# A change to a kernel

A Trainium2 kernel in raw Bass. Each change is traced through the code before it is run; then its result is given, and at the end why.

## The inputs

From the reference program:

~~~python
D_MODEL = 1024
BATCH = 1
SEQ = 512
DEPTH = 2
EXPAND = 2
D_INNER = EXPAND * D_MODEL
HEAD_DIM = 64
ROPE_THETA = 500000.0
ROPE_DIM = HEAD_DIM // 4
BLOCK = 128
EPS = 1e-6
DA_WIDTH = D_INNER // 2
DA_VDIM = 2 * HEAD_DIM
DA_HEADS = DA_WIDTH // DA_VDIM
HG_WIDTH = D_INNER - DA_WIDTH
HG_EXPAND = 128
HG_HEADS = HG_WIDTH // HG_EXPAND
HG_CHUNK = 64
SW_HEADS = D_INNER // HEAD_DIM
SW_KV_HEADS = SW_HEADS // 8
SW_WINDOW = 128
N_EVEN = (DEPTH + 1) // 2
N_ODD = DEPTH // 2
EVEN_SIZES = (DA_WIDTH, DA_WIDTH, DA_WIDTH, DA_WIDTH,
              HG_WIDTH, HG_WIDTH, HG_WIDTH, HG_WIDTH, HG_WIDTH)
ODD_SIZES = (D_INNER, SW_KV_HEADS * HEAD_DIM, SW_KV_HEADS * HEAD_DIM, D_INNER)
EVEN_IN = sum(EVEN_SIZES)
ODD_IN = sum(ODD_SIZES)
kernel_name = "hybrid_diffattn_hgrn2_swa_encoder"
_drawn_inputs = setup_inputs
def setup_inputs(seed: int = 0) -> dict:
    key = jax.random.key(seed)
    ks = jax.random.split(key, 16)
    f32 = jnp.float32
    nrm = lambda k, shp, sc: jax.random.normal(k, shp, f32) * sc
    return {
        "x": nrm(ks[0], (BATCH, SEQ, D_MODEL), 1.0),
        "norm_even": 1.0 + nrm(ks[1], (N_EVEN, D_MODEL), 0.02),
        "w_in_even": nrm(ks[2], (N_EVEN, D_MODEL, EVEN_IN), D_MODEL ** -0.5),
        "lambda_qk": nrm(ks[3], (N_EVEN, 4, HEAD_DIM), 0.1),
        "subln_w": 1.0 + nrm(ks[4], (N_EVEN, DA_VDIM), 0.02),
        "hgrn_norm_w": 1.0 + nrm(ks[5], (N_EVEN, HG_EXPAND), 0.02),
        "hgrn_lb_logits": nrm(ks[6], (2, N_EVEN, HG_WIDTH), 0.5),
        "w_out_even": nrm(ks[7], (N_EVEN, D_INNER, D_MODEL), D_INNER ** -0.5),
        "norm_odd": 1.0 + nrm(ks[8], (N_ODD, D_MODEL), 0.02),
        "w_in_odd": nrm(ks[9], (N_ODD, D_MODEL, ODD_IN), D_MODEL ** -0.5),
        "sink_logits": nrm(ks[10], (N_ODD, SW_HEADS), 0.5),
        "w_out_odd": nrm(ks[11], (N_ODD, D_INNER, D_MODEL), D_INNER ** -0.5),
        "final_norm": 1.0 + nrm(ks[12], (D_MODEL,), 0.02),
    }
def setup_inputs(seed=0):
    import zlib
    import numpy as np
    out = dict(_drawn_inputs(seed))
    spreads = {}
    factors = {'norm_even': 3.165,
     'lambda_qk': 8.0,
     'subln_w': 8.0,
     'hgrn_norm_w': 6.455,
     'norm_odd': 8.0,
     'sink_logits': 8.0,
     'final_norm': 2.893}
    for name, (base, spread) in spreads.items():
        noise = np.random.default_rng([zlib.crc32(name.encode()), seed]).standard_normal(out[name].shape)
        drawn = base * np.exp(spread * noise) if base else spread * noise
        out[name] = __import__('jax').numpy.asarray(drawn.astype(out[name].dtype))
    for name, factor in factors.items():
        out[name] = (out[name] * factor).astype(out[name].dtype)
    return out
~~~

## The kernel

This version passes the check below. Parts that the changes do not touch are left out, as marked.

~~~python
from contextlib import ExitStack
import numpy as np
import concourse.bass as bass
from concourse import mybir
ALU = mybir.AluOpType
ACT = mybir.ActivationFunctionType
AX_X = mybir.AxisListType.X
F32 = mybir.dt.float32
F32R = mybir.dt.float32r
BF16 = mybir.dt.bfloat16
U8 = mybir.dt.uint8
P = 128
SEQ = 512
DM = 1024
KT = DM // P
DI = 2 * DM
HD = 64
ROPE = HD // 4
NC = SEQ // P
HEADS = 8
# ... lines 21 to 25 left out
SCALE = HD ** -0.5
LAM_INIT = 0.8 - 0.6 * 1.0
EPS = 1e-6
MASKED = -1e30
EXP_LOG = "natural_log_exp_and_others"
DMA = 16
SWAP = list(range(ROPE // 2, ROPE)) + list(range(ROPE // 2)) + list(range(ROPE, 32))
class Count:
    def __init__(self, sem, per=0, lead=0, unit=1):
        self.sem, self.per, self.lead, self.unit = sem, per, lead, unit
    def at(self, h, n):
        return self.unit * (self.lead + self.per * h + n)
    def due(self, h, n):
        return not isinstance(self.at(h, n), int) or self.at(h, n) > 0
# ... lines 40 to 44 left out
        self.full = Count(ctx.enter_context(nc.semaphore(f"{name}_full")), per, lead)
        self.free = Count(ctx.enter_context(nc.semaphore(f"{name}_free")), per, lead)
# ... lines 47 to 51 left out
    return pe.matmul(out, lo, moving_hi, start=False, stop=stop)
class Root:
    def __init__(self, nc, ctx, name, xT, ones, eps, squares, rstd):
        sem = lambda s: Count(ctx.enter_context(nc.semaphore(f"{name}_{s}")))
# ... lines 56 to 63 left out
    def add(self, dve, k):
# ... lines 65 to 78 left out
        act.activation(self.rstd, self.rstd, ACT.Exp, scale=-0.5).then_inc(self.rooted.sem, 1)
class Unscaled:
    def __init__(self, nc, ctx, name, xT, w, hH, hL):
        sem = lambda s: Count(ctx.enter_context(nc.semaphore(f"{name}_{s}")))
# ... lines 83 to 113 left out
def even_layer(nc, w_raw, w_hi, w_lo, wn, rstd, xT, eye, ones, rope, eps, x, w_in, w_out, norm, lam, subln, hgw,
               rope_d, levels_d, eye_d, w_in_next, norm_next, over):
    with ExitStack() as ctx:
        sb = lambda name, shape, dt=F32: ctx.enter_context(nc.sbuf_tensor(name, shape, dt))
        sem = lambda name, *a, **k: Count(ctx.enter_context(nc.semaphore(name)), *a, **k)
# ... lines 119 to 126 left out
        probs = sb("probs", [P, 2, SEQ])
# ... lines 128 to 132 left out
        small = sb("small", [P, 64])
        gf, gb = sb("gf", [P, NC, LP]), sb("gb", [P, NC, LP])
        lf = sb("lf", [P, SEQ])
        keys = sb("keys", [P, 2, SEQ])
        query = sb("query", [P, SEQ])
# ... lines 138 to 148 left out
        row_max, neg_max = small[:, 0:8], small[:, 8:16]
        row_sum, weight = small[:, 16:24], small[:, 24:32]
# ... lines 151 to 159 left out
        S = [Bank(nc, ctx, "score0", 10, 0), Bank(nc, ctx, "score1", 9, 0)]
        O, W = Bank(nc, ctx, "out", 6, -4), Bank(nc, ctx, "wide", 4, -3)
        T = Bank(nc, ctx, "turn", 8, 0)
# ... lines 163 to 165 left out
        landed = sem("constants_landed", unit=DMA)
# ... lines 167 to 170 left out
        ready = sem("constants_ready")
# ... lines 172 to 181 left out
        peak, neg_peak = sem("row_max", 8), sem("neg_row_max", 4)
# ... lines 183 to 238 left out
        def _(sp):
            sp.dma_start(eye[:], eye_d).then_inc(x_landed[0].sem, DMA)
            sp.dma_start(wn[:, 0], norm).then_inc(norm_landed.sem, DMA)
            def load_x(i):
                for a in range(2):
                    part = x[2 * a * P:2 * (a + 1) * P, i * SEQ:(i + 1) * SEQ].rearrange("(t p) d -> p t d", p=P)
# ... lines 245 to 330 left out
        def _(pe):
# ... lines 332 to 579 left out
        def _(act):
# ... lines 581 to 642 left out
            def key(h, d):
                act.wait_ge(log_key.sem, log_key.at(h, d + 1))
                act.activation(soft[:, d], keys[:, d], ACT.Exp).then_inc(key_exp.sem, 1)
            def soft_max(h, t):
                act.wait_ge(neg_peak.sem, neg_peak.at(h, t + 1))
                if mixing.due(h, 4 * t):
                    act.wait_ge(mixing.sem, mixing.at(h, 4 * t))
                for c in range(2):
                    i = 2 * t + c
                    act.activation(probs[:, c], S[c][:], ACT.Exp, bias=neg_max[:, i:i + 1], scale=SCALE,
                                   accum_out=row_sum[:, i:i + 1]).then_inc(S[c].free.sem, 1)
            def weigh_second(h, t):
                act.wait_ge(mixing.sem, mixing.at(h, 4 * t + 2))
                act.activation(probs[:, 1], probs[:, 1], ACT.Copy,
                               scale=weight[:, 2 * t + 1:2 * t + 2]).then_inc(mixing.sem, 1)
# ... lines 658 to 671 left out
            def far_decays(h):
# ... lines 673 to 675 left out
                act.activation(total[:, 0], gf[:, :, P], ACT.Exp).then_inc(far_exp.sem, 1)
                act.activation(total[:, 1], gb[:, :, P], ACT.Exp).then_inc(far_exp.sem, 1)
                act.wait_ge(key_both.sem, key_both.at(h, 1))
                act.activation(chunked(soft[:, 0, 0:3 * P]), gf[:, 1:NC, 1:LP], ACT.Exp).then_inc(far_exp.sem, 1)
                act.wait_ge(far_diff.sem, far_diff.at(h, 2))
                act.activation(decay[:, 1, 0:3 * P], decay[:, 1, 0:3 * P], ACT.Exp).then_inc(far_exp.sem, 1)
                if S[0].full.due(h, 0):
                    act.wait_ge(S[0].full.sem, S[0].full.at(h, 0))
                act.activation(scaled[:, 0, 1, 0:3 * P], decay[:, 0, 0:3 * P], ACT.Exp).then_inc(far_exp.sem, 1)
                act.wait_ge(shifted.sem, shifted.at(h, 2))
                act.activation(scaled[:, 1, 1, 0:3 * P], keys[:, 1, P:4 * P], ACT.Exp).then_inc(far_exp.sem, 1)
# ... lines 687 to 698 left out
            def near_decays(h, i):
# ... lines 700 to 704 left out
                act.activation(scaled[:, i % 2], buf(i)[:, :, :], ACT.Exp).then_inc(near_exp.sem, 1)
# ... lines 706 to 723 left out
            for t, into in enumerate((decay, soft, turned, probs)):
                for i in range(2):
                    act.wait_ge(x_landed[i].sem, x_landed[i].at(0, 2 if i else 3))
                act.activation(into[:, :, :].rearrange("p a t -> p (a t)"), x_tiles[t // 2][:, t % 2, :], ACT.Square,
                               accum_out=x_squares[:, t:t + 1]).then_inc(rms.squared.sem, 1)
# ... lines 729 to 732 left out
            act.activation(lam_e, lam_e, ACT.Exp).then_inc(lam_steps.sem, 1)
# ... lines 734 to 847 left out
        def _(dve):
            dve.sem_inc(O.free.sem, 1)
            dve.sem_inc(W.free.sem, 1)
            for at, value in ((ones, 1.0), (eps, EPS), (gf[:, :, 0:1], 0.0), (gb[:, :, 0:1], 0.0)):
                dve.memset(at, value).then_inc(ready.sem, 1)
            dve.wait_ge(ready.sem, ready.at(0, 1))
            dve.tensor_copy(ones_r[:], ones).then_inc(ready.sem, 1)
# ... lines 855 to 857 left out
            def scale(h, n, into):
                bank, use = bank_of(n)
                dve.wait_ge(bank.full.sem, bank.full.at(h, use))
                dve.tensor_tensor(into, bank[:], x_rstd[:], ALU.mult).then_inc(bank.free.sem, 1)
# ... lines 862 to 865 left out
            def scale_rope():
                dve.wait_ge(rope_landed.sem, rope_landed.at(0, 1))
                dve.wait_ge(rms.rooted.sem, rms.rooted.at(0, 1))
                for i in range(2):
                    dve.tensor_tensor(rope[:, i], rope[:, i], x_rstd[:], ALU.mult).then_inc(rope_scaled.sem, 1)
                dve.wait_ge(rope_scaled.sem, rope_scaled.at(0, 2))
            def first_lambda():
                dve.wait_ge(landed.sem, landed.at(0, 5))
                pairs = yn[:, 0:4 * HD].rearrange("p (a c d) -> p a c d", a=2, c=2)
                prod = yn[:, 4 * HD:6 * HD].rearrange("p (a d) -> p a d", a=2)
                dve.tensor_tensor(prod, pairs[:, :, 0, :], pairs[:, :, 1, :], ALU.mult).then_inc(lam_steps.sem, 1)
                dve.wait_ge(lam_steps.sem, lam_steps.at(0, 1))
                dve.tensor_reduce(lam_e, prod, AX_X, ALU.add).then_inc(lam_steps.sem, 1)
            def last_lambda():
                dve.tensor_copy(level_mask[:], mask_raw).then_inc(ready.sem, 1)
# ... lines 881 to 883 left out
                dve.tensor_scalar(lam_t, lam_t, LAM_INIT, None, ALU.add).then_inc(lam_steps.sem, 1)
                dve.wait_ge(lam_steps.sem, lam_steps.at(0, 5))
                dve.wait_ge(ready.sem, ready.at(0, 6))
            def gates(h, d):
# ... lines 888 to 894 left out
                dve.tensor_tensor(keys[:, d], lf[:], keys[:, d], ALU.subtract).then_inc(log_key.sem, 1)
                for c in range(NC):
                    dve.tensor_tensor_scan(g[:, c, 1:LP], ones, lf[:, c * P:(c + 1) * P], 0.0, ALU.mult,
                                           ALU.add).then_inc(summed.sem, 1)
            def maxima(h, t):
                if neg_peak.due(h, t):
                    dve.wait_ge(neg_peak.sem, neg_peak.at(h, t))
                for c in range(2):
                    i = 2 * t + c
                    dve.wait_ge(S[c].full.sem, S[c].full.at(h, t + 1))
                    dve.tensor_reduce(row_max[:, i:i + 1], S[c][:], AX_X, ALU.max).then_inc(peak.sem, 1)
                dve.wait_ge(peak.sem, peak.at(h, 2 * t + 2))
                dve.tensor_scalar(neg_max[:, 2 * t:2 * t + 2], row_max[:, 2 * t:2 * t + 2], -SCALE, None,
                                  ALU.mult).then_inc(neg_peak.sem, 1)
# ... lines 909 to 911 left out
            def weigh(h, t):
# ... lines 913 to 917 left out
                dve.reciprocal(weight[:, 2 * t:2 * t + 2], row_sum[:, 2 * t:2 * t + 2]).then_inc(mixing.sem, 1)
                dve.wait_ge(mixing.sem, mixing.at(h, 4 * t + 1))
                dve.tensor_tensor(b, b, lam_t, ALU.mult).then_inc(mixing.sem, 1)
            def mixes(h, t):
# ... lines 922 to 925 left out
                dve.scalar_tensor_tensor(out=mix[:], in0=probs[:, 0], scalar=weight[:, 2 * t:2 * t + 1],
                                         in1=probs[:, 1], op0=ALU.mult, op1=ALU.subtract).then_inc(mixing.sem, 1)
            def add_out(h, js):
                for j in js:
# ... lines 930 to 933 left out
                    dve.tensor_tensor(xT[:, j], xT[:, j], bank[:], ALU.add).then_inc(bank.free.sem, 1)
            def normalize(h, m):
# ... lines 936 to 939 left out
                dve.scalar_tensor_tensor(out=yn[:], in0=O[:], scalar=w[:, 0:1], in1=rstd[:], op0=ALU.mult,
                                         op1=ALU.mult).then_inc(O.free.sem, 1)
            def gate_and_split(h, m):
# ... lines 943 to 946 left out
                dve.scalar_tensor_tensor(out=yn[:], in0=yn[:], scalar=factor, in1=gate[:], op0=ALU.mult,
                                         op1=ALU.mult).then_inc(count.sem, 1)
# ... lines 949 to 958 left out
            def rotate(h, n):
# ... lines 960 to 964 left out
                dve.tensor_tensor(turned[:, 0], bank[:], rope[:, 0], ALU.mult).then_inc(roped.sem, 1)
                dve.stream_shuffle(turned[:, 1], bank[:], SWAP).then_inc(bank.free.sem, 1)
                dve.wait_ge(bank.free.sem, bank.free.at(h, use))
                dve.tensor_tensor(turned[:, 1], turned[:, 1], rope[:, 1], ALU.mult).then_inc(roped.sem, 1)
                dve.wait_ge(roped.sem, roped.at(h, i + 2))
                dve.tensor_tensor(turned[:, 0], turned[:, 0], turned[:, 1], ALU.add).then_inc(roped.sem, 1)
# ... lines 971 to 978 left out
            def shift_keys(h):
# ... lines 980 to 983 left out
                dve.tensor_tensor(chunked(keys[:, 1]), chunked(keys[:, 1]), gb[:, :, 0:P],
                                  ALU.add).then_inc(shifted.sem, 1)
            def far_differences(h):
# ... lines 987 to 992 left out
                dve.tensor_tensor(chunked(decay[:, 0, 0:3 * P]), edge(gf), chunked(keys[:, 0, 0:3 * P]),
                                  ALU.add).then_inc(far_diff.sem, 1)
            def both_keys(h):
# ... lines 996 to 998 left out
                dve.tensor_tensor(key_sum, soft[:, 0], soft[:, 1], ALU.add).then_inc(key_both.sem, 1)
            def place_diagonal(h):
# ... lines 1001 to 1003 left out
                dve.tensor_tensor(att_diag, chunked(S[0][:]), eye[:].unsqueeze(1).broadcast_to([P, NC, P]),
                                  ALU.mult).then_inc(S[0].free.sem, 1)
            def far_scale(h):
# ... lines 1007 to 1010 left out
                mul = lambda out, a, b: dve.tensor_tensor(out, a, b, ALU.mult).then_inc(far_scaled.sem, 1)
                by = lambda out, a, s: dve.tensor_scalar(out, a, s, None, ALU.mult).then_inc(far_scaled.sem, 1)
# ... lines 1013 to 1021 left out
            def near_differences(h, i):
# ... lines 1023 to 1032 left out
                dve.tensor_tensor(key_left, mid_f, key_f, ALU.add).then_inc(near_diff.sem, 1)
# ... lines 1034 to 1036 left out
            def near_scale(h, i):
                dve.wait_ge(near_exp.sem, near_exp.at(h, i + 1))
                dve.tensor_tensor(scaled[:, i % 2, 1], query[:], scaled[:, i % 2, 1],
                                  ALU.mult).then_inc(near_scaled.sem, 1)
# ... lines 1041 to 1045 left out
            def low_out(h, m):
                dve.wait_ge(o_high.sem, o_high.at(h, m + 1))
                hi, lo = (last_hi[:, m], last_lo[m]) if final(h) else (o_hi[:, m], o_lo[:, m])
# ... lines 1049 to 1054 left out
            def place_level(h, i):
# ... lines 1056 to 1060 left out
                dve.sem_inc(place_go.sem, 1)
# ... lines 1062 to 1238 left out
            for j in range(1, KT):
                add_out(HEADS, [j])
                over.raw.split_low(dve, j - 1)
            over.raw.split_low(dve, KT - 1)
            for j in range(1, KT):
                rms_next.add(dve, j)
def odd_layer(nc, w_raw, w_hi, w_lo, rstd, xT, eye, rope, eps, w_in, w_out, norm_out, sink_d, band_d, out, over):
    with ExitStack() as ctx:
        sb = lambda name, shape, dt=F32: ctx.enter_context(nc.sbuf_tensor(name, shape, dt))
        sem = lambda name, *a, **k: Count(ctx.enter_context(nc.semaphore(name)), *a, **k)
        SLOTS = 4
        hH, hL = over.hH, over.hL
        w_raw = w_raw + [sb("w_raw3", [P, KT, P])]
        w_hi, w_lo = w_hi + [sb("w_hi3", [P, KT, P], F32R)], w_lo + [sb("w_lo3", [P, KT, P], F32R)]
# ... lines 1253 to 1259 left out
        probs = sb("probs2", [P, 2, 2, 3 * P])
# ... lines 1261 to 1265 left out
        vt = sb("vt2", [P, SEQ])
        turned = sb("turned2", [P, 2, SEQ])
        soft = sb("soft2", [P, 2, SEQ])
# ... lines 1269 to 1280 stand in the diff
        T = [Bank(nc, ctx, f"odd_turn{a}", 8, a) for a in range(2)]
        O, W = Bank(nc, ctx, "odd_out", 4), Bank(nc, ctx, "odd_wide", 6, -5)
        ready, landed = sem("odd_constants_ready"), sem("odd_constants_landed", unit=DMA)
        w_in_sem = over.w_landed
        load_go = sem("odd_load_go")
# ... lines 1286 to 1292 stand in the diff
        rope_scaled = sem("rope_scaled")
        sink_shift, sink_exp = sem("sink_shifted", 2), sem("sink_exp", 2)
        weighed = sem("weighed", 4)
        probs_high = [sem(f"turned_probs_high{a}", 8) for a in range(2)]
# ... lines 1297 to 1308 left out
        final_landed, stores = sem("final_norm_landed", unit=DMA), sem("stored", unit=DMA)
# ... lines 1310 to 1333 left out
        def window(t):
            lo, hi = max(0, t - 1), min(NC - 1, t + 1)
            return lo, hi - lo + 1
        def tile_use(half, t):
            return NC * half + t + 1
# ... lines 1339 to 1342 left out
        def _(sp):
            def load(h, n):
                if n != 1:
                    sp.wait_ge(w_low.sem, w_low.at(h, n - SLOTS))
                sp.sem_inc(load_go.sem, 1)
# ... lines 1348 to 1350 left out
                else:
                    col = (KT * P, gates + KT * P, P, gates + P)[(n - 1) % 4] + (h + (n - 1) // 4) * P
                s = slot(n)
                sp.dma_start(w_raw[s][:], w_cols[:, :, bass.ds(col, P)]).then_inc(w_in_sem[s].sem, DMA)
            def load_out(h, m):
                if o_low.due(h, m - 1):
                    sp.wait_ge(o_low.sem, o_low.at(h, m - 1))
                sp.sem_inc(load_go.sem, 1)
                row = m * DM + h * P
                sp.dma_start(o_raw[:, m], w_out[bass.ds(row, P), :]).then_inc(o_in[m].sem, DMA)
            def load_last(m):
# ... lines 1362 to 1364 left out
                sp.dma_start(w_raw[s][:, :, :].rearrange("p k c -> p (k c)"),
                             w_out[row:row + P, :]).then_inc(w_in_sem[s].sem, DMA)
            def move_q(h, half, roped_to):
                sp.wait_ge(roped.sem, roped.at(h, roped_to))
                for c in range(2):
                    for i in range(2):
                        sp.dma_start(qs[HD * i:HD * i + HD, half, c, :].bitcast(F32),
                                     parts[HD * c:HD * c + HD, i, :].bitcast(F32)).then_inc(q_moved.sem, DMA)
            def move_k(g, roped_to):
                sp.wait_ge(roped.sem, roped.at(0, roped_to))
                for c in range(2):
                    to = ks[:, (2 * g + c) * 2 * SEQ:(2 * g + c + 1) * 2 * SEQ].rearrange("p (i t) -> p i t", i=2)
                    for i in range(2):
                        sp.dma_start(to[HD * i:HD * i + HD].bitcast(F32),
# ... lines 1379 to 1385 stand in the diff
            load(0, 3)
            move_k(1, 0)
            def iteration(h, zeroth, last):
                for n in (4,) if zeroth else (3, 4):
# ... lines 1390 to 1395 left out
                sp.sem_inc(load_go.sem, 1)
                move_q(h, 1, 5)
                if not last:
# ... lines 1399 to 1402 left out
                    sp.wait_ge(S[1].full.sem, S[1].full.at(h, tile_use(0, 3)))
                    sp.sem_inc(load_go.sem, 1)
# ... lines 1405 to 1409 left out
            sp.dma_start(w_final, norm_out.broadcast_to([P, DM])).then_inc(final_landed.sem, DMA)
            for t, scalar_n, vector_n in ((0, 0, 2), (1, 1, 3)):
# ... lines 1412 to 1414 left out
                sp.dma_start(out[t * P:(t + 1) * P, :], rows[t]).then_inc(stores.sem, DMA)
            for t, i, kept, n in ((2, 0, kept_scalar, 2), (2, 1, kept_vector, 4), (3, 1, kept_vector, 5)):
                sp.wait_ge(kept.sem, kept.at(0, n))
                sp.dma_start(out[t * P:(t + 1) * P, i * SEQ:(i + 1) * SEQ],
                             rows[t][:, i * SEQ:(i + 1) * SEQ]).then_inc(stores.sem, DMA)
            sp.wait_ge(stores.sem, stores.at(0, 6))
        @block.tensor
        def _(pe):
            def proj(h, n, first=0, end=KT):
# ... lines 1424 to 1432 left out
                for k in range(first, end):
                    mm = split_product(pe, bank[:], w_hi[s][:, k], w_lo[s][:, k], hH[:, k], hL[:, k],
                                       k == 0, k == KT - 1)
                if end == KT:
                    mm.then_inc(bank.full.sem, through(h, n))
            def scores(h, half, t):
                lo, n = window(t)
                if t == 0:
                    pe.wait_ge(q_moved.sem, q_moved.at(h, 4 * half))
                for a in range(2):
                    if S[a].free.due(h, tile_use(half, t) - 1):
                        pe.wait_ge(S[a].free.sem, S[a].free.at(h, tile_use(half, t) - 1))
# ... lines 1445 to 1461 stand in the diff
                        mm = pe.transpose(T[a][:, j * P:(j + 1) * P], probs[:, t % 2, a, j * P:(j + 1) * P], eye[:])
                    mm.then_inc(T[a].full.sem, 1)
            def values(h, half, t, group):
                lo, n = window(t)
                if t % 2 == 0 and O.free.due(h, 2 * half + t // 2):
                    pe.wait_ge(O.free.sem, O.free.at(h, 2 * half + t // 2))
                for a in range(2):
                    pe.wait_ge(T[a].free.sem, T[a].free.at(h, tile_use(half, t)))
                at = O[:, (t % 2) * 2 * P:(t % 2 + 1) * 2 * P]
                for j in range(n):
                    value = v[:, lo + j, 2 * half + group].rearrange("p i f -> p (i f)")
                    for part in range(2):
                        mm = pe.matmul(at, value, probsT[:, part, j].rearrange("p a q -> p (a q)"),
                                       start=j == 0 and part == 0, stop=j == n - 1 and part == 1)
                if t % 2 == 1:
                    mm.then_inc(O.full.sem, 1)
            def turn_weight(h_before, before, use):
# ... lines 1479 to 1481 left out
                for t in range(NC):
                    mm = pe.transpose(W[:, t * P:(t + 1) * P], spread[:, 2 * t:2 * t + 2].rearrange("p a f -> p (a f)"),
                                      eye[:])
# ... lines 1485 to 1494 left out
            def turn_values(g):
# ... lines 1496 to 1498 left out
                for c in range(NC):
                    mm = pe.transpose(T[0][:, c * P:(c + 1) * P], vt[:, c * P:(c + 1) * P], eye[:])
                mm.then_inc(v_turned.sem, 1)
            def first_head():
                proj(0, -3)
                turn_values(0)
                proj(0, -2)
# ... lines 1506 to 1512 stand in the diff
                pe.wait_ge(v_kept.sem, v_kept.at(0, 2))
                turns(0, 0, 0)
                scores(0, 0, 1)
# ... lines 1516 to 1604 left out
            def last_values(t):
                lo, n = window(t)
                if t == 2:
                    pe.wait_ge(PB[1].free.sem, PB[1].free.at(HEADS - 1, 1))
                for a in range(2):
                    pe.wait_ge(T[a].free.sem, T[a].free.at(HEADS - 1, tile_use(1, t)))
# ... lines 1611 to 1625 left out
            def turn_back(t, i):
                bank, use = ROWS[t, i]
                pe.wait_ge(bank.free.sem, bank.free.at(HEADS - 1, use - 1))
                for k in range(4):
                    added_bank, added_use = ADDED[t // 2, i][k // 2]
                    pe.wait_ge(added_bank.free.sem, added_bank.free.at(HEADS - 1, added_use))
                    mm = pe.transpose(bank[:, k * P:(k + 1) * P], xT[:, 4 * i + k, t * P:(t + 1) * P], eye[:])
# ... lines 1633 to 1687 left out
        def _(act):
# ... lines 1689 to 1695 left out
            def high_out(h, m):
                act.wait_ge(o_in[m].sem, o_in[m].at(h, 1))
                act.wait_ge(W.full.sem, W.full.at(h, 6))
# ... lines 1699 to 1711 stand in the diff
                    act.wait_ge(T[a].full.sem, T[a].full.at(h, tile_use(half, t)))
                    act.activation(probsT[:, 0, 0:n, a], chunked(T[a][:, 0:n * P]),
                                   ACT.Copy).then_inc(probs_high[a].sem, 1)
# ... lines 1715 to 1727 left out
            def exp_sink(h, half):
                act.wait_ge(sink_shift.sem, sink_shift.at(h, half + 1))
                at = weight[:, 8 * half:8 * half + 8]
                act.activation(at, at, ACT.Exp).then_inc(sink_exp.sem, 1)
# ... lines 1732 to 1797 left out
            def exp_pair_sink(p):
                act.wait_ge(pair_shift.sem, pair_shift.at(0, p + 1))
                at = weight[:, 8 + 4 * p:12 + 4 * p]
                act.activation(at, at, ACT.Exp).then_inc(pair_exp.sem, 1)
# ... lines 1802 to 1810 left out
            def square_rows(p, ats):
                for n, (t, i) in ats:
                    act.wait_ge(row_turned[p].sem, row_turned[p].at(0, n))
                    act.activation(ks[:, (2 * t + i) * SEQ:(2 * t + i + 1) * SEQ], ROWS[t, i][0][:], ACT.Square,
                                   accum_out=row_squares[:, t, i:i + 1]).then_inc(row_squared[p].sem, 1)
            def root_rows(p):
                at = row_rstd[:, 2 * p:2 * p + 2]
                act.wait_ge(row_rooted[p].sem, row_rooted[p].at(0, 1))
                act.activation(at, at, ACT.Ln, bias=eps, scale=1.0 / DM).then_inc(row_rooted[p].sem, 1)
                act.wait_ge(row_rooted[p].sem, row_rooted[p].at(0, 2))
                act.activation(at, at, ACT.Exp, scale=-0.5).then_inc(row_rooted[p].sem, 1)
            def scale_weighted(t, i, n):
# ... lines 1823 to 1825 left out
                act.activation(at, at, ACT.Copy, scale=row_rstd[:, t:t + 1]).then_inc(kept_scalar.sem, 1)
# ... lines 1827 to 1861 left out
            act.dma_start(out[3 * P:4 * P, 0:SEQ], rows[3][:, 0:SEQ]).then_inc(stores.sem, DMA)
        @block.vector
        def _(dve):
            def scale_rope():
                dve.wait_ge(over.rope_landed.sem, over.rope_landed.at(0, 1))
                for i in range(2):
                    dve.tensor_tensor(rope[:, i], rope[:, i], rstd[:], ALU.mult).then_inc(rope_scaled.sem, 1)
                dve.wait_ge(rope_scaled.sem, rope_scaled.at(0, 2))
            def take_values(g):
# ... lines 1871 to 1873 left out
                dve.tensor_tensor(vt[:], PB[1][:], rstd[:], ALU.mult).then_inc(PB[1].free.sem, 1)
            def scale_gate(h, n, half, weight_use=None):
# ... lines 1876 to 1879 left out
                dve.tensor_tensor(gate[:, half], bank[:], rstd[:], ALU.mult).then_inc(bank.free.sem, through(h, n))
            ROTATED = {-5: -15, -3: -10, -1: -5, 0: 0, 1: 0, 3: 5}
            def rotate(h, n):
# ... lines 1883 to 1887 left out
                dve.tensor_tensor(turned[:, 0], bank[:], rope[:, 0], ALU.mult).then_inc(roped.sem, 1)
                dve.stream_shuffle(turned[:, 1], bank[:], SWAP).then_inc(bank.free.sem, through(h, n))
                dve.wait_ge(bank.free.sem, bank.free.at(h, use))
                dve.tensor_tensor(turned[:, 1], turned[:, 1], rope[:, 1], ALU.mult).then_inc(roped.sem, 1)
                dve.wait_ge(roped.sem, roped.at(h, i + 2))
                dve.tensor_tensor(turned[:, 0], turned[:, 0], turned[:, 1], ALU.add).then_inc(roped.sem, 1)
            def part(h, n):
# ... lines 1895 to 1899 left out
                    dve.wait_ge(q_moved.sem, q_moved.at(0, 0))
                elif n > 0:
                    dve.wait_ge(q_moved.sem, q_moved.at(h, 4 * (n // 2)))
                dve.tensor_copy(parts[:, 0], turned[:, 0]).then_inc(roped.sem, 1)
# ... lines 1904 to 1920 stand in the diff
                    dve.wait_ge(probs_high[a].sem, probs_high[a].at(h, tile_use(half, t)))
                    dve.tensor_tensor(probsT[:, 1, 0:n, a], chunked(T[a][:, 0:n * P]),
                                      probsT[:, 0, 0:n, a].bitcast(F32), ALU.subtract).then_inc(T[a].free.sem, 1)
            def keep_values(g):
                dve.wait_ge(v_high.sem, v_high.at(0, g + 1))
# ... lines 1926 to 1932 stand in the diff
            def weigh(h, half):
# ... lines 1934 to 1940 stand in the diff
            def add_halves(h, half, i):
                dve.wait_ge(swap.sem, swap.at(h, 4 * half + 2 * i + 2))
                by_head = O[:].rearrange("p (t a q) -> p t a q", t=2, a=2)
                to = chunked(summed[:])[:, 2 * i:2 * i + 2]
                dve.tensor_tensor(to[0:HD], by_head[0:HD, :, 0], swapped[0:HD, 0:2],
                                  ALU.add).then_inc(added.sem, 1)
                dve.tensor_tensor(to[HD:P], by_head[HD:P, :, 1], swapped[HD:P, 0:2],
                                  ALU.add).then_inc(O.free.sem, 1)
            def apply_weight(h, before, use):
                dve.wait_ge(W.full.sem, W.full.at(h, use))
                dve.tensor_tensor(gated[:, before], W[:], gate[:, before], ALU.mult).then_inc(W.free.sem, 1)
            def scale_y(h_before, before, h, use):
# ... lines 1953 to 1955 left out
                dve.tensor_tensor(gated[:, before], gated[:, before], summed[:], ALU.mult).then_inc(scaled_y.sem, 1)
# ... lines 1957 to 1960 left out
            def add_out(h, j):
# ... lines 1962 to 1964 left out
                dve.tensor_tensor(xT[:, j], xT[:, j], bank[:], ALU.add).then_inc(bank.free.sem, 1)
# ... lines 1966 to 1977 left out
            low(0, -2)
            rotate(0, -5)
            part(0, -5)
# ... lines 1981 to 1989 stand in the diff
            take_values(1)
            low(0, 0)
            low(0, 1)
            def half_step(h, half, zeroth, last):
# ... lines 1994 to 2018 left out
                if first:
                    part(0, -1)
# ... lines 2021 to 2024 left out
                if not zeroth:
                    rotate(h, 2 * half + 1)
                    part(h, 2 * half + 1)
# ... lines 2028 to 2031 left out
                if first:
                    low(0, 2)
                    part(0, 0)
                elif zeroth:
                    rotate(0, 3)
                    part(0, 3)
# ... lines 2038 to 2066 left out
            def add_late(j, bank, use):
                dve.wait_ge(bank.full.sem, bank.full.at(HEADS - 1, use))
                dve.tensor_tensor(xT[:, j], xT[:, j], bank[:], ALU.add).then_inc(bank.free.sem, 1)
# ... lines 2070 to 2073 left out
            def add_last_halves():
                dve.wait_ge(swap.sem, swap.at(HEADS - 1, 8))
                by_head = PB[1][:].rearrange("p (t a q) -> p t a q", t=2, a=2)
                to = chunked(summed[:])[:, 2:4]
                dve.tensor_tensor(to[0:HD], by_head[0:HD, :, 0], swapped[0:HD, 0:2],
                                  ALU.add).then_inc(added.sem, 1)
# ... lines 2080 to 2086 stand in the diff
            def weigh_pair(p):
# ... lines 2088 to 2094 stand in the diff
            def gate_pair(p):
                dve.wait_ge(PB[1].free.sem, PB[1].free.at(HEADS - 1, 1))
                dve.wait_ge(added.sem, added.at(HEADS - 1, 2 + p + 1))
                if p:
# ... lines 2099 to 2101 left out
                dve.tensor_tensor(gated[:, 1, pair(p)], gate[:, 1, pair(p)], summed[:, pair(p)],
                                  ALU.mult).then_inc(pair_gated.sem, 1)
            def weight_pair(p):
                dve.wait_ge(W.full.sem, W.full.at(HEADS - 1, 7 + p))
                dve.wait_ge(pair_gated.sem, pair_gated.at(0, p + 1))
                dve.tensor_tensor(gated[:, 1, pair(p)], gated[:, 1, pair(p)], W[:, pair(p)],
                                  ALU.mult).then_inc(W.free.sem, 1)
# ... lines 2109 to 2112 left out
            def add_two(p, j):
                bank, use = TWO[p, j]
                dve.wait_ge(bank.full.sem, bank.full.at(HEADS - 1, use))
                dve.tensor_tensor(xT[:, j:j + 2, pair(p)], xT[:, j:j + 2, pair(p)], chunked(bank[:], 2 * P),
                                  ALU.add).then_inc(bank.free.sem, 1)
            def sum_rows(p):
                at = slice(2 * p, 2 * p + 2)
                dve.wait_ge(row_squared[p].sem, row_squared[p].at(0, 4))
                dve.tensor_tensor(row_rstd[:, at], row_squares[:, at, 0], row_squares[:, at, 1],
                                  ALU.add).then_inc(row_rooted[p].sem, 1)
            def weight_rows(t, i, n):
                cols = slice(i * SEQ, (i + 1) * SEQ)
                dve.wait_ge(row_squared[t // 2].sem, row_squared[t // 2].at(0, n))
                dve.tensor_tensor(rows[t][:, cols], ROWS[t, i][0][:], w_final[:, cols],
                                  ALU.mult).then_inc(row_weighted.sem, 1)
            def scale_weighted(t, i, n):
# ... lines 2129 to 2131 left out
                dve.tensor_scalar(at, at, row_rstd[:, t:t + 1], None, ALU.mult).then_inc(kept_vector.sem, 1)
            def keep_rows(t, i):
                cols = slice(i * SEQ, (i + 1) * SEQ)
                dve.wait_ge(row_rooted[t // 2].sem, row_rooted[t // 2].at(0, 3))
                dve.scalar_tensor_tensor(out=rows[t][:, cols], in0=ROWS[t, i][0][:], scalar=row_rstd[:, t:t + 1],
                                         in1=w_final[:, cols], op0=ALU.mult, op1=ALU.mult).then_inc(kept_vector.sem, 1)
# ... lines 2138 to 2193 left out
def hybrid_encoder(nc, x, norm_even, w_in_even, lambda_qk, subln_w, hgrn_norm_w, w_out_even, norm_odd, w_in_odd,
                   sink_logits, w_out_odd, final_norm, rope_d, levels_d, eye_d, band_d, out):
    with ExitStack() as ctx:
        sb = lambda name, shape, dt=F32: ctx.enter_context(nc.sbuf_tensor(name, shape, dt))
        xT = sb("xT", [P, KT, SEQ])
        eye, ones, eps = sb("eye", [P, P]), sb("ones", [P, P]), sb("eps", [P, 1])
        rope = sb("rope", [P, 2, SEQ])
        rstd, wn = sb("rstd", [P, SEQ]), sb("wn", [P, 2, KT])
        w_raw = [sb(f"w_raw{i}", [P, KT, P]) for i in range(3)]
        w_hi, w_lo = ([sb(f"w_{part}{i}", [P, KT, P], F32R) for i in range(3)] for part in ("hi", "lo"))
        over = Handover(nc, ctx, xT, wn, ones[:], eps[:], rstd[:])
        even_layer(nc, w_raw, w_hi, w_lo, wn, rstd, xT, eye, ones[:], rope, eps[:], x, w_in_even,
                   w_out_even, norm_even, lambda_qk, subln_w,
                   hgrn_norm_w, rope_d, levels_d, eye_d, w_in_odd, norm_odd, over)
        odd_layer(nc, w_raw, w_hi, w_lo, rstd, xT, eye, rope, eps[:], w_in_odd, w_out_odd, final_norm, sink_logits,
                  band_d, out, over)
def constants():
    f32 = np.float32
    inv = f32(500000.0) ** (-np.arange(0, ROPE, 2, dtype=f32) / f32(ROPE))
    ang = np.arange(SEQ, dtype=f32)[None, :] * inv[:, None].astype(f32)
    cos, sin = np.cos(ang).astype(f32), np.sin(ang).astype(f32)
    rope = np.zeros((P, 2, SEQ), f32)
# ... lines 2216 to 2218 left out
        rope[base:base + n, 0] = rope[base + n:base + 2 * n, 0] = cos
        rope[base:base + n, 1] = -sin
        rope[base + n:base + 2 * n, 1] = sin
    i = np.arange(P)
# ... lines 2223 to 2229 stand in the diff
    import concourse.bacc as bacc
    from concourse.bass_utils import run_bass_kernel_spmd as run
    x, w_in_even, w_out_even = np.asarray(x), np.asarray(w_in_even), np.asarray(w_out_even)
    assert x.shape == (1, SEQ, DM) and np.asarray(hgrn_lb_logits).shape[1] == 1
    column = lambda a, n: np.ascontiguousarray(np.asarray(a).reshape(n, P).T)
    const = constants()
    arrays = {
        "x": x[0], "norm_even": column(norm_even, KT), "w_in_even": w_in_even[0],
        "lambda_qk": np.asarray(lambda_qk).reshape(1, 4 * HD), "subln_w": column(subln_w, 1),
        "hgrn_norm_w": column(hgrn_norm_w, 1), "w_out_even": w_out_even[0], "norm_odd": column(norm_odd, KT),
        "w_in_odd": np.asarray(w_in_odd)[0], "sink_logits": np.asarray(sink_logits).reshape(1, 2 * PAIRS),
        "w_out_odd": np.asarray(w_out_odd)[0], "final_norm": np.asarray(final_norm).reshape(1, DM),
        "rope": const["rope"], "levels": const["levels"], "eye": const["eye"], "band": const["band"],
# ... lines 2243 to 2245 left out
    for name, a in arrays.items():
        feeds[f"in_{name}"] = a = np.ascontiguousarray(a)
# ... lines 2248 to 2251 left out
~~~

## The check

Each version is built for the chip and then run in the instruction-level simulator with its race detector on. The run must end, and the outputs must be finite and agree with the reference within bounds. A version can fail by a data race, a semaphore race, a deadlock, NaN or inf, wrong values, a read of memory that it has not written, or a refusal by the build. The simulator fills memory that was never written with NaN and refuses most reads of bytes that still belong to an earlier tile.

## Change 1, to the kernel above

~~~diff
--- before.py
+++ after.py
@@ -1269,12 +1269,12 @@
         small = sb("small2", [P, 64])
         sink, neg_sink = sb("sink", [P, 2 * PAIRS]), sb("neg_sink", [P, 2 * PAIRS])
         row_squares, row_rstd = sb("row_squares", [P, NC, 2]), sb("row_rstd", [P, NC])
-        band_raw = sb("band_raw", [P, 2, P])
-        band, eye_b = sb("band", [P, 2, P], BF16), sb("eye_b", [P, P], BF16)
+        band = sb("band", [P, 3 * P])
+        lowest = sb("lowest", [P, 2, 2])
         w_final = soft[:, :, :].rearrange("p a t -> p (a t)")
         rows = [w[:, :, :].rearrange("p k c -> p (k c)") for w in w_raw]
         swapped = vt[:].rearrange("p (t q) -> p t q", q=P)
-        row_max, neg_max = small[:, 0:16], small[:, 16:32]
+        neg_max = small[:, 16:32]
         row_sum, weight = small[:, 32:48], small[:, 48:64]
         PB = over.PB
         S = [Bank(nc, ctx, f"odd_score{a}", 8) for a in range(2)]
@@ -1286,7 +1286,9 @@
         w_high, w_low = sem("odd_weights_high", 4, 3), sem("odd_weights_low", 4, 3)
         o_in = [sem(f"odd_out_weights{m}_landed", 1, 0, unit=DMA) for m in range(2)]
         o_high, o_low = sem("odd_out_weights_high", 2), sem("odd_out_weights_low", 2)
-        peak, neg_peak = sem("odd_row_max", 16), sem("odd_neg_row_max", 8)
+        masked = [sem(f"odd_scores_masked{a}", 8) for a in range(2)]
+        softened = [sem(f"odd_probs_ready{a}", 8) for a in range(2)]
+        lowered, mask_go = sem("odd_sinks_taken", 2), sem("odd_mask_go")
         roped = sem("odd_roped", 10, 15)
         k_moved, q_moved = sem("odd_k_moved", unit=DMA), sem("odd_q_moved", 8, 4, unit=DMA)
         v_turned, v_kept = sem("odd_v_turned"), sem("odd_v_kept")
@@ -1379,7 +1381,7 @@
                                      parts[HD * c:HD * c + HD, :, :].bitcast(F32)).then_inc(k_moved.sem, DMA)
             load(0, 1)
             sp.dma_start(sink[:], sink_d.broadcast_to([P, 2 * PAIRS])).then_inc(landed.sem, DMA)
-            sp.dma_start(band_raw[:], band_d).then_inc(landed.sem, DMA)
+            sp.dma_start(band[:], band_d).then_inc(landed.sem, DMA)
             move_k(0, -10)
             move_q(0, 0, -5)
             load(0, 2)
@@ -1445,17 +1447,13 @@
                     at, query = S[a][:, 0:n * P], qs[:, half, a, t * P:(t + 1) * P]
                     for part in range(2):
                         keys = ks[:, bass.ds((2 * key_head(h, half) + part) * SEQ + lo * P, n * P)]
-                        mm = pe.matmul(at, query, keys, start=part == 0, stop=False)
-                    if t > 0:
-                        mm = pe.matmul(S[a][:, 0:P], eye_b[:], band[:, 0], start=False, stop=t == NC - 1)
-                    if t < NC - 1:
-                        mm = pe.matmul(S[a][:, (n - 1) * P:n * P], eye_b[:], band[:, 1], start=False, stop=True)
+                        mm = pe.matmul(at, query, keys, start=part == 0, stop=part == 1)
                     mm.then_inc(S[a].full.sem, 1)
             def turns(h, half, t):
                 _, n = window(t)
                 for a in range(2):
                     use = tile_use(half, t)
-                    pe.wait_ge(S[a].free.sem, S[a].free.at(h, tile_use(half, t)))
+                    pe.wait_ge(softened[a].sem, softened[a].at(h, tile_use(half, t)))
                     if T[a].free.due(h, use - 1):
                         pe.wait_ge(T[a].free.sem, T[a].free.at(h, use - 1))
                     for j in range(n):
@@ -1506,7 +1504,6 @@
                 proj(0, -1)
                 turn_values(1)
                 proj(0, 0, 0, 3)
-                pe.wait_ge(ready.sem, ready.at(0, 3))
                 pe.wait_ge(k_moved.sem, k_moved.at(0, 4))
                 scores(0, 0, 0)
                 proj(0, 0, 3)
@@ -1699,13 +1696,12 @@
                 act.activation(o_hi[:, m], o_raw[:, m], ACT.Copy).then_inc(o_high.sem, 1)
             def soft_max(h, half, t):
                 _, n = window(t)
-                act.wait_ge(neg_peak.sem, neg_peak.at(h, tile_use(half, t)))
                 for a in range(2):
                     i = 8 * half + 2 * t + a
-                    if T[a].full.due(h, tile_use(half, t) - 2):
-                        act.wait_ge(T[a].full.sem, T[a].full.at(h, tile_use(half, t) - 2))
-                    act.activation(probs[:, t % 2, a, 0:n * P], S[a][:, 0:n * P], ACT.Exp, bias=neg_max[:, i:i + 1],
-                                   scale=SCALE, accum_out=row_sum[:, i:i + 1]).then_inc(S[a].free.sem, 1)
+                    at = probs[:, t % 2, a, 0:n * P]
+                    act.wait_ge(masked[a].sem, masked[a].at(h, tile_use(half, t)))
+                    act.activation(at, at, ACT.Exp, bias=neg_max[:, i:i + 1], scale=-1.0,
+                                   accum_out=row_sum[:, i:i + 1]).then_inc(softened[a].sem, 1)
             def high_turn(h, half, t):
                 _, n = window(t)
                 for a in range(2):
@@ -1904,17 +1900,26 @@
                 dve.wait_ge(roped.sem, roped.at(h, i + 4))
                 dve.tensor_tensor(parts[:, 1], turned[:, 0], parts[:, 0].bitcast(F32),
                                   ALU.subtract).then_inc(roped.sem, 1)
+            def take_sinks(h, half):
+                if masked[1].due(h, 4 * half - 4):
+                    dve.wait_ge(masked[1].sem, masked[1].at(h, 4 * half - 4))
+                dve.tensor_copy(lowest[:, half], neg_sink[:, bass.ds(2 * KT * half + 2 * h, 2)]).then_inc(lowered.sem, 1)
             def maxima(h, half, t):
-                _, n = window(t)
-                i = 8 * half + 2 * t
+                lo, n = window(t)
+                i, at = 8 * half + 2 * t, (lo - t + 1) * P
+                if t == 0:
+                    take_sinks(h, half)
+                    dve.wait_ge(lowered.sem, lowered.at(h, half + 1))
                 for a in range(2):
                     dve.wait_ge(S[a].full.sem, S[a].full.at(h, tile_use(half, t)))
-                    dve.tensor_reduce(row_max[:, i + a:i + a + 1], S[a][:, 0:n * P], AX_X,
-                                      ALU.max).then_inc(peak.sem, 1)
-                dve.wait_ge(peak.sem, peak.at(h, i + 2))
-                sinks = neg_sink[:, bass.ds(2 * KT * half + 2 * h, 2)]
-                dve.scalar_tensor_tensor(out=neg_max[:, i:i + 2], in0=row_max[:, i:i + 2], scalar=-SCALE, in1=sinks,
-                                         op0=ALU.mult, op1=ALU.min).then_inc(neg_peak.sem, 1)
+                    if T[a].full.due(h, tile_use(half, t) - 2):
+                        dve.wait_ge(T[a].full.sem, T[a].full.at(h, tile_use(half, t) - 2))
+                    dve.sem_inc(mask_go.sem, 1)
+                    dve.tensor_tensor_reduce(out=probs[:, t % 2, a, 0:n * P], in0=S[a][:, 0:n * P],
+                                             in1=band[:, at:at + n * P], scale=-SCALE, scalar=lowest[:, half, a:a + 1],
+                                             op0=ALU.add, op1=ALU.min,
+                                             accum_out=neg_max[:, i + a:i + a + 1]).then_inc(masked[a].sem, 1)
+                    dve.sem_inc(S[a].free.sem, 1)
             def low_turn(h, half, t):
                 _, n = window(t)
                 for a in range(2):
@@ -1926,7 +1931,8 @@
                 dve.tensor_tensor(v[:, :, 2 * g:2 * g + 2, 1], T[0][:].rearrange("p (c e f) -> p c e f", e=2, f=HD),
                                   v[:, :, 2 * g:2 * g + 2, 0].bitcast(F32), ALU.subtract).then_inc(v_kept.sem, 1)
             def shift_sink(h, half):
-                dve.wait_ge(neg_peak.sem, neg_peak.at(h, tile_use(half, NC - 1)))
+                for a in range(2):
+                    dve.wait_ge(masked[a].sem, masked[a].at(h, tile_use(half, NC - 1)))
                 sinks = sink[:, bass.ds(2 * KT * half + 2 * h, 2)].unsqueeze(1).broadcast_to([P, NC, 2])
                 by_tile = lambda ap: ap[:, 8 * half:8 * half + 8].rearrange("p (t a) -> p t a", a=2)
                 dve.tensor_tensor(by_tile(weight), by_tile(neg_max), sinks, ALU.add).then_inc(sink_shift.sem, 1)
@@ -1934,7 +1940,7 @@
                 at = slice(8 * half, 8 * half + 8)
                 dve.wait_ge(sink_exp.sem, sink_exp.at(h, half + 1))
                 for a in range(2):
-                    dve.wait_ge(S[a].free.sem, S[a].free.at(h, tile_use(half, NC - 1)))
+                    dve.wait_ge(softened[a].sem, softened[a].at(h, tile_use(half, NC - 1)))
                 dve.tensor_tensor(weight[:, at], weight[:, at], row_sum[:, at], ALU.add).then_inc(weighed.sem, 1)
                 dve.wait_ge(weighed.sem, weighed.at(h, 2 * half + 1))
                 dve.reciprocal(weight[:, at], weight[:, at]).then_inc(weighed.sem, 1)
@@ -1981,9 +1987,7 @@
             low(0, -1)
             dve.wait_ge(landed.sem, landed.at(0, 2))
             dve.tensor_scalar(neg_sink[:], sink[:], -1.0, None, ALU.mult).then_inc(ready.sem, 1)
-            dve.tensor_copy(band[:], band_raw[:]).then_inc(ready.sem, 1)
-            dve.tensor_copy(eye_b[:], eye[:]).then_inc(ready.sem, 1)
-            dve.wait_ge(ready.sem, ready.at(0, 3))
+            dve.wait_ge(ready.sem, ready.at(0, 1))
             rotate(0, -3)
             keep_values(0)
             part(0, -3)
@@ -2080,7 +2084,8 @@
                 dve.tensor_tensor(to[HD:P], by_head[HD:P, :, 1], swapped[HD:P, 0:2],
                                   ALU.add).then_inc(PB[1].free.sem, 1)
             def shift_pair_sink(p):
-                dve.wait_ge(neg_peak.sem, neg_peak.at(HEADS - 1, tile_use(1, 2 * p + 1)))
+                for a in range(2):
+                    dve.wait_ge(masked[a].sem, masked[a].at(HEADS - 1, tile_use(1, 2 * p + 1)))
                 sinks = sink[:, 2 * KT + 2 * (HEADS - 1):2 * KT + 2 * HEADS].unsqueeze(1).broadcast_to([P, 2, 2])
                 by_tile = lambda ap: ap[:, 8 + 4 * p:12 + 4 * p].rearrange("p (t a) -> p t a", a=2)
                 dve.tensor_tensor(by_tile(weight), by_tile(neg_max), sinks, ALU.add).then_inc(pair_shift.sem, 1)
@@ -2088,7 +2093,7 @@
                 at = slice(8 + 4 * p, 12 + 4 * p)
                 dve.wait_ge(pair_exp.sem, pair_exp.at(0, p + 1))
                 for a in range(2):
-                    dve.wait_ge(S[a].free.sem, S[a].free.at(HEADS - 1, tile_use(1, 2 * p + 1)))
+                    dve.wait_ge(softened[a].sem, softened[a].at(HEADS - 1, tile_use(1, 2 * p + 1)))
                 dve.tensor_tensor(weight[:, at], weight[:, at], row_sum[:, at], ALU.add).then_inc(pair_weighed.sem, 1)
                 dve.wait_ge(pair_weighed.sem, pair_weighed.at(0, 2 * p + 1))
                 dve.reciprocal(weight[:, at], weight[:, at]).then_inc(pair_weighed.sem, 1)
@@ -2223,7 +2228,7 @@
     levels = np.stack([(i[:, None] >> l + 1 == i[None, :] >> l + 1) & (i[:, None] >> l != i[None, :] >> l)
                        for l in range(LEVELS)], 1).astype(f32)
     q, k = i[:, None], i[None, :]
-    band = np.stack([np.where(k >= q, 0.0, MASKED), np.where(k <= q, 0.0, MASKED)], 1).astype(f32)
+    band = np.concatenate([np.where(k >= q, 0.0, MASKED), 0.0 * (q + k), np.where(k <= q, 0.0, MASKED)], 1).astype(f32)
     return {"rope": rope, "levels": levels, "eye": np.eye(P, dtype=f32), "band": band}
 def kernel(x, norm_even, w_in_even, lambda_qk, subln_w, hgrn_norm_w, hgrn_lb_logits, w_out_even, norm_odd, w_in_odd,
            sink_logits, w_out_odd, final_norm):
~~~

### Trace

1. The hunks, in order.
- Buffers: `band_raw`, bf16 `band` and `eye_b` become fp32 `band` [P, 384] and `lowest` [P, 2, 2]; `row_max` goes.
- Counters: `peak`, `neg_peak` go; `masked[a]` (8), `softened[a]` (8), `lowered` (2), `mask_go` come.
- SP loads `band` directly.
- PE `scores` loses the mask matmuls; `turns` waits on `softened`; `first_head` loses `ready` 3.
- ACT `soft_max` works in place on `probs`, with scale -1.0.
- DVE gains `take_sinks`; `maxima` uses `tensor_tensor_reduce` and increments `S[a].free` itself.
- `shift_sink`, `weigh`, `shift_pair_sink` and `weigh_pair` move their waits; `ready` target is now 1.
- Host `band` becomes a 128 x 384 concatenation.

2. Space. The old mask data took 1024 + 512 + 256 = 1792 bytes per partition. The new takes 1536 + 16 = 1552. It shrinks.

3. Does each tile get the right mask columns? `at = (lo - t + 1) * P`. For t=0: lo=0, n=2, at=128, columns 128..383: zeros, then `k <= q`. For t=1: lo=0, n=3, at=0, all three blocks. For t=3: lo=2, n=2, at=0, columns 0..255: `k >= q`, then zeros. The removed matmuls put `band[:, 0]` on the first block for t>0 and `band[:, 1]` on the last for t<3. The identity matmul keeps row q on partition q. The masks agree.

4. Arithmetic. The call gives add as `op0`, min as `op1`, `scale=-SCALE`, `scalar=lowest`. With scale applied to the sum and the scalar as starting value, `probs` holds -SCALE*(S+band) and `neg_max` holds min(-sink, that minimum). ACT then forms exp(SCALE*(S+band) + neg_max), as before. A masked entry is 1.25e29 before ACT and exp gives 0. The starting value replaces the old min with `sinks`. The Trainium skill does not say how this builder orders scale and op0; the parameters fit this reading exactly.

5. Operand legality. `S[a]` is the only PSUM tensor input, `band` and the scalar are SBUF, and the output is SBUF fp32. This satisfies the Trainium skill's PSUM page, which allows a VectorE instruction at most one PSUM tensor input. All operands start at partition 0 and span 128 partitions, so there is also no mismatch of quadrants.

6. First reads of new names. `band` and `sink` each add 16 to `landed`; DVE waits for `landed.at(0, 2)` = 32, then writes `neg_sink` and waits for `ready` 1. That is before the first maxima. `take_sinks` writes `lowest[:, half]`, and `lowered.at(h, half + 1)` is 1, 2 for head 0, 3, 4 for head 1, 15, 16 for head 7. The reader waits for it. PE no longer reads `band` or `eye_b`, so dropping its `ready` wait loses no producer.

7. Can `take_sinks` overwrite `lowest` under a reader? At h=3, half=0 it waits for `masked[1]` = 24 - 4 = 20, which is head 2, tile use 4, the last reader of half 0. At h=3, half=1 it waits for 24, the last tile of head 2. The a=0 reader precedes a=1 on DVE, and the skill's TensorE page calls the VectorE queue strict FIFO. At h=0 `due` is false for half 0 (-4) and half 1 (0), where no old reader exists.

8. Reuse of `probs`. At tile use u, DVE waits for `T[a].full` at u-2, so transposes from the same t%2 buffer have completed. Those followed `softened[a]` at u-2, so the ACT write there is also over. For use 3 of head 0 this needs turn 1; for use 1 of head 1 it needs count 8-1=7. The wait moved from ACT to the engine that now writes first, with the same lead handling.

9. Reuse of `neg_max`. Its ACT reader no longer gates `S.free`. A slot returns after eight tiles, and `T.full` at u-2 of the new head implies `softened` at u-2, far beyond the old slot's reader. `shift_sink` is a DVE reader and waits on `masked`. `row_sum` readers wait on `softened`, incremented by the producing ACT instruction. These close.

10. `dve.sem_inc(S[a].free.sem, 1)` follows the reduce without a wait on `masked[a]`. Is it a completion signal? By the skill's PSUM page a sequencer-only semaphore operation can fire while the previous engine instruction is still in flight. The increment alone therefore proves nothing about the read of `S[a]`, and a PE write to the same bank needs another edge.

11. Testing that edge on printed calls. `first_head` issues `scores(0, 0, 0)`, later `turns(0, 0, 0)`, then `scores(0, 0, 1)`. The turns wait for both `softened[a]` = 1. ACT increments `softened` after waiting on `masked[a]` = 1, which is attached to the reduce reading `S[a]`. PE waits in program order, so the next scores write starts after that read finished, whatever the early `S.free` says. A middle tile in the same order, turns with use 2 before scores with use 3, gets the same edge. Lines 1516 to 1604, which hold the steady order, are left out. No printed line puts scores ahead of the preceding turns.

12. Does the early increment upset other counts? `S[a].free` still grows by one per tile, 8 per head, and its printed tile waits use use-1. `mask_go` is only incremented. Sequencer increments on DVE stay in program order, so no wait gains a second possible source in the tile range. The tail's `S` users are mostly in omitted tables; the turns of the last tile wait on `softened` 64, which would order writes placed after them.

13. Deadlock. DVE now waits for `T.full` at u-2 after `S.full` at u. With printed order, scores u follows turns u-1 on PE, hence also turns u-2, so this wait needs nothing new. ACT needs `masked` from DVE, and PE needs `softened` from ACT: the chain runs one way. PE's three accumulating matmuls become two with `start` on part 0 and `stop` on part 1, a complete group.

14. Weighing. Masks, signs, sink starts and buffer reuse close. The riskiest new access is the reduce reading `S[a]` with its free count posted early; the `softened` wait in `turns` closes it wherever turns precede the next scores, as in the printed head. A remaining danger is an unprinted order that reverses them, which would be a data race on PSUM. The forecast is a pass.

Verdict before the run: it passes the check (chance of passing: 66 in 100).

### Result

The version failed with a data race.

~~~text
PsumBankConflict: PSUM bank conflict (core 0): PE WRITE(bank_odd_score0) and the earlier DVE READ(bank_odd_score0) both use PSUM bank 2, partitions 0-31, and nothing orders them: the earlier instruction is DVE instruction #1928 and engine PE is only synchronized with DVE instructions through #1927.
Prior Instruction I-7959 : DVE TENSOR_TENSOR_REDUCE_ADD_MIN out=[dt.float32@probs2_set+768:[[1536, 128], [1, 256]], dt.float32@small2_set+30:[[64, 128], [1, 1]]] in=[dt.float32@bank_odd_score0_set:[[512, 128], [1, 256]], dt.float32@band_set:[[384, 128], [1, 256]], dt.float32@lowest_set+2:[[4, 128], [1, 1]], -0.125] isa_opcode=174 verify=True op_name=TENSOR_TENSOR_REDUCE_ADD_MIN rd1_en=True subdim=0 shape=CustomDveShape.TTSS imm2=0.0 row=1 perf_max=0 stateful=False 
Current Instruction I-6476 :  PE Matmult wait:S[odd_score0_free]>=64 out=[dt.float32@bank_odd_score0_set:[[512, 128], [1, 256]]] in=[dt.float32r@parts2_set:[[1024, 128], [1, 256]], dt.float32r@w_hi1_set+256:[[1024, 128], [1, 128]]] start_tensor_calc=True stop_tensor_calc=False tile_size=(128, 128) tile_position=(0, 0) 
~~~

## Trying a fix

Steps 10 and 14 found it: DVE reduce #1928 still reads `bank_odd_score0` when the separate increment supplies head 7's eighth count, PE's `>=64`. The increment must follow `masked[a]`. Waiting there covers both score banks and keeps the completion increment that ACT needs.

~~~diff
--- before.py
+++ after.py
@@ -1920,4 +1920,5 @@
                                              op0=ALU.add, op1=ALU.min,
                                              accum_out=neg_max[:, i + a:i + a + 1]).then_inc(masked[a].sem, 1)
+                    dve.wait_ge(masked[a].sem, masked[a].at(h, tile_use(half, t)))
                     dve.sem_inc(S[a].free.sem, 1)
             def low_turn(h, half, t):
~~~

DVE now sees the reduce complete before it posts `S[a].free`, so PE's wait for 64 also covers that read. All counts and space stay unchanged. The awaited `masked[a]` increment belongs to the instruction just issued, so no cycle arises, and its next increment comes after the wait. What remains is a left-out wait that used `S[a].free` to mean ACT had finished; the printed ones were moved. A pass is likely. Chance of passing: 86 in 100.

The patched version passed the check.

The run confirms the cure in the simulator; the patched version was not run on a chip. The release now follows the finished read on both score banks. The patch gives up an overlap: DVE stands at the wait after the a=0 reduce before it issues the a=1 reduce. Both waits and increments could instead stand after the loop, which no run tested. The change itself stays whole.

## Why change 1 failed

The deciding rule is on the Trainium skill's PSUM page: a sequencer-only semaphore operation waits for dispatch, not completion. In the earlier passing kernel the `S[a].free` increment rode on the ACT exponential that read the bank.

A chip would be exposed too: the same page reports that overlapping access to one bank and quadrant raises `PSUM_COLLISION` and corrupts reads. This kernel on a chip: not run.

The trace in hindsight. Steps 11 and 12 hold the error. Step 10 stated the right rule, that the increment alone "proves nothing about the read of `S[a]`". Step 11 then closed it with the head's order, turns before the next scores. Step 12 waved the tail through: turns waiting on `softened` 64 "would order writes placed after them". The tail's calls are left out, but the message shows PE synchronized with DVE only through #1927, so no such turns stood before the matmul that failed.

Printed code spoke against the assumption. `Bank.free` is the general release that any writer relies on, and the tail's `turn_back` gates its transposes on `bank.free.sem` of whichever bank a table names. That counter is sound on its own only if each increment comes after the read has completed, which the patched version ensures.

Step 7 is not contradicted by the runs, though the FIFO rule it cites for the a=0 reader of `lowest` states queue order, not completion. The recounted numbers in steps 2, 3 and 7 hold. In step 8 the count 7 is right for `T[0]` only: `T[1]` is built with lead 1, so its count there is 1+8-1=8. The code computes this itself, and it plays no part in the fault. Step 13's "three accumulating matmuls" is right for tiles 0 and 3 only: tiles 1 and 2 had both mask matmuls, so four became two. That plays no part in the fault either.

To carry over. When a change moves a PSUM bank's release to another engine or instruction, check that the free increment is attached to the instruction that reads the bank or to a later compute instruction of the same engine, or follows a wait for the read's completion or an explicit drain of the reading engine. Where a bare `sem_inc` posts it instead, with neither such a wait nor an explicit drain before it, the order must come through another semaphore, and must be shown for every writer that waits on that free count, the tail's included.
